# A change to a kernel

A Trainium2 kernel in Tile. Each change is traced through the code before it is run; then its result is given, and at the end why.

## The inputs

From the reference program:

~~~python
D_MODEL = 1024
BATCH = 1
SEQ = 1024
DEPTH = 1
DEC_BATCH = 8
DEC_SEQ = 1
PAST_LEN = 4096
PAGE_SIZE = 128
N_HEADS_A = 8
HEAD_DIM_A = 64
D_ATTN = N_HEADS_A * HEAD_DIM_A
DILATED_PATTERNS = ((128, 1), (512, 4), (2048, 16))
MAX_WINDOW = 2048
NUM_BUCKETS = 32
MAX_DISTANCE = 2048
N_HEADS_B = 16
HEAD_DIM_B = 64
D_INNER = N_HEADS_B * HEAD_DIM_B
N_SSM_GROUPS = 2
HEADS_PER_GROUP = N_HEADS_B // N_SSM_GROUPS
D_STATE = 128
CONV_WIDTH = 4
SSD_CHUNK = 128
D_XBC = D_INNER + 2 * N_SSM_GROUPS * D_STATE
D_MIX = D_ATTN + D_INNER
D_IN_PROJ = 3 * D_ATTN + D_INNER + D_XBC + N_HEADS_B
N_MEM = 256
N_HEADS_X = 4
HEAD_DIM_X = D_MODEL // N_HEADS_X
D_FF = ((8 * D_MODEL // 3 + 127) // 128) * 128
EPS = 1e-6
NEG_INF = -1e30
kernel_name = "hymba_dilated_ssd_macaron_step"
~~~

The reference program's inputs, by name, type and shape:

~~~text
x_prompt: float32 [1, 1024, 1024]
x_sample: float32 [8, 1, 1024]
cache_win_k: float32 [1, 8, 2048, 8, 64]
cache_win_v: float32 [1, 8, 2048, 8, 64]
cache_conv: float32 [1, 8, 3, 1536]
state_ssm: float32 [1, 8, 16, 64, 128]
cache_mem_k: float32 [1, 8, 256, 4, 256]
cache_mem_v: float32 [1, 8, 256, 4, 256]
mem_prompt: float32 [1, 256, 1024]
rel_bias: float32 [32, 8]
g_ffn1: float32 [1, 1024]
w1_gate: float32 [1, 1024, 2816]
w1_up: float32 [1, 1024, 2816]
w1_down: float32 [1, 2816, 1024]
g_mix: float32 [1, 1024]
w_in: float32 [1, 1024, 4112]
conv_w: float32 [1, 4, 1536]
conv_b: float32 [1, 1536]
dt_bias: float32 [1, 16]
a_log: float32 [1, 16]
d_skip: float32 [1, 16]
g_ssm: float32 [1, 1024]
w_out: float32 [1, 1536, 1024]
g_mem: float32 [1, 1024]
w_ck: float32 [1, 1024, 1024]
w_cv: float32 [1, 1024, 1024]
g_cross: float32 [1, 1024]
w_cq: float32 [1, 1024, 1024]
w_co: float32 [1, 1024, 1024]
g_ffn2: float32 [1, 1024]
w2_gate: float32 [1, 1024, 2816]
w2_up: float32 [1, 1024, 2816]
w2_down: float32 [1, 2816, 1024]
g_final: float32 [1024]
~~~

## The kernel

This version passes the check below. Parts that the changes do not touch are left out, as marked.

~~~python
import math
from contextlib import ExitStack, nullcontext
import numpy as np
import concourse.bass as bass
import concourse.tile as tile
from concourse import mybir
from concourse._compat import with_exitstack
F32 = mybir.dt.float32
F32R = mybir.dt.float32r
I32 = mybir.dt.int32
AF = mybir.ActivationFunctionType
OP = mybir.AluOpType
PSUM = bass.MemoryType.PSUM
DRAM = bass.MemoryType.DRAM
SEQ = 1024
NDEC = 8
T = SEQ + NDEC
DM = 1024
DFF = 2816
KD = DM // 128
EPS = 1e-6
NEG = -1e30
TGS = ((0, 344), (344, 344), (688, 344))
NTT = SEQ // 128
# ... lines 25 to 33 left out
def _shape_constants():
# ... lines 35 to 45 left out
    bd64 = ((r64 % 8)[:, None] == (np.arange(512) // 64)[None]).astype(np.float32)
    g64 = ((r64 // 8)[:, None] == np.arange(8)[None]).astype(np.float32)
    return {"hot": hot, "lnc": lncb, "bd64": bd64, "g64": g64}
@with_exitstack
def tile_step(ctx, tc, a, o, dbg=None):
# ... lines 51 to 54 left out
    dp = pool(name="scratch", bufs=1, space=DRAM)
    tp = pool(name="temps", bufs=2)
    rp = pool(name="rows", bufs=1)
    wp = pool(name="weights", bufs=3)
# ... lines 59 to 61 left out
    def A(name, dt=F32R):
        return ap.tile([128, T], dt, name=name, tag="A", bufs=16)
    def X(k, name="x", dt=F32):
        tag, bufs = (("x1", 4), ("x1", 4), ("x2", 2), ("x3", 2))[k // 2]
        return xp.tile([128, T], dt, name=name, tag=tag, bufs=bufs)
    def H(tag, name, dt=F32):
        return hp_.tile([128, 1040], dt, name=name, tag=tag, bufs=3)
    def tmp(name, tag=None, shape=(128, 344), dt=F32, bufs=None):
        return tp.tile(list(shape), dt, name=name, tag=tag or name, bufs=bufs)
    def sq_():
        return tmp("sq", bufs=4)
    def acc_():
        return tmp("acc", bufs=3)
    def tap(name, tiles, rows=128):
        if name in dbg:
            for i, t in enumerate(tiles):
                nc.sync.dma_start(dbg[name][i * rows:(i + 1) * rows], t)
    ip = cp.tile([128, 128], I32, name="ip")
    nc.gpsimd.iota(ip, pattern=[[1, 128]], base=0, channel_multiplier=-1)
    ident = cp.tile([128, 128], F32, name="ident")
    nc.vector.tensor_scalar(ident, ip, 0.0, None, op0=OP.is_equal)
# ... lines 83 to 86 left out
    one_g = cp.tile([128, 1], F32, name="one_g")
    nc.vector.memset(one_g, 1.0 / 512)
    st = {"weng": nc.vector}
    def boost():
        return tc.high_priority(offset=st["off"]) if st.get("off") else nullcontext()
    def phase(es, side="left", **pools):
        for key, bufs in pools.items():
            st["n"] = st.get("n", 0) + 1
            st[key] = es.enter_context(tc.tile_pool(name=f"{key}{st['n']}", bufs=bufs, side=side,
                                                    reuse_waits="tile"))
    pp = pool(name="psum", bufs=1, space=PSUM)
    def PD(name="pd"):
        return pp.tile([128, 512], F32, name=name, tag="d", bufs=3)
    def PT(name="pt"):
        return pp.tile([128, 4, 128], F32, name=name, tag="t", bufs=2)
    def PO(name="po"):
        return pp.tile([128, 512], F32, name=name, tag="o", bufs=1)
    flat = lambda p: p.rearrange("p a b -> p (a b)")
# ... lines 105 to 121 left out
    def gain(name, k):
        c = cols[name] + k
        return gv[:, c:c + 1]
    def rstd(out, ms):
        pn, n = out.shape
        v, y, w = (tmp(nm, shape=(128, 4), bufs=4)[:pn, :n] for nm in ("rs_v", "rs_y", "rs_w"))
        nc.vector.tensor_scalar(v, ms, EPS, None, op0=OP.add)
        nc.vector.tensor_scalar(w.bitcast(I32), v.bitcast(I32), 1, None, op0=OP.logical_shift_right)
        nc.vector.tensor_scalar(y.bitcast(I32), w.bitcast(I32), -1.0, float(0x5f3759df), op0=OP.mult, op1=OP.add)
        for i in range(3):
            nc.vector.scalar_tensor_tensor(w, y, -0.5, y, op0=OP.mult, op1=OP.mult)
            nc.vector.tensor_mul(w, w, v)
            nc.vector.scalar_tensor_tensor(out if i == 2 else y, w, 1.5, y, op0=OP.add, op1=OP.mult)
    QS = (0, 115, 229)
    def rstd_row(acc, one):
        p = PT("prow")
        pf = flat(p)
        for j, q in enumerate(QS):
            nc.tensor.matmul(pf[:115, 400 + j:401 + j], acc[:, q:q + 115], one, start=True, stop=True)
        c = tmp("rs_c", shape=(128, 4), bufs=4)
        rstd(c[:115, :3], pf[:115, 400:403])
        for j, q in enumerate(QS):
            nc.tensor.transpose(pf[:, q:q + 115], c[:115, j:j + 1].to_broadcast([115, 128]), ident[:115, :115])
        return pf[:, :344]
    def norm(g):
        return {"g": g, "xh": [A(f"xh{k}") for k in range(KD)], "xl": [A(f"xl{k}") for k in range(KD)],
                "acc": [acc_() for _ in TGS], "r": rp.tile([128, T], F32, name="r", tag="r")}
    def nstat(N, x, k, ti):
        t0, n = TGS[ti]
        s = slice(t0, t0 + n)
        acc = N["acc"][ti]
# ... lines 153 to 158 left out
    def nsplit(N, x, k, ti):
        t0, n = TGS[ti]
# ... lines 161 to 164 left out
    def wload(src, tags=("wh", "wl"), eng=None):
        with boost():
            own = tags[0] == "wh"
            raw = wp.tile([128, 1040], F32, name="wr", tag="wr", bufs=2)
            w = src.shape[1] * (src.shape[2] if len(src.shape) == 3 else 1)
            dst = raw[:, :w]
            if len(src.shape) == 3:
                dst = dst.rearrange("p (k c) -> p k c", c=src.shape[2])
            nc.sync.dma_start(dst, src)
            q = wp if own else st["dp"]
            hi = q.tile([128, 1024], F32R, name=tags[0], tag=tags[0], bufs=2 if own else 3)
            lo = q.tile([128, 1024], F32R, name=tags[1], tag=tags[1], bufs=2 if own else 3)
            nc.scalar.copy(hi[:, :w], raw[:, :w])
            e = eng or st["weng"]
            e.tensor_sub(lo[:, :w], raw[:, :w], hi[:, :w].bitcast(F32))
        return hi, lo
    def blk(W, k, n=128):
        return W[0][:, k * n:(k + 1) * n], W[1][:, k * n:(k + 1) * n]
    def dense(ps, prods):
        last, i = len(prods) * 3 - 1, 0
        for (wh, wl), (h, l) in prods:
            for w, v in ((wh, h), (wh, l), (wl, h)):
                nc.tensor.matmul(ps, w, v, start=i == 0, stop=i == last)
# ... lines 188 to 194 stand in the diff
            HH = {}
            for m in range(m0, m0 + c):
                G = first[0] if m == 0 else wload(cols_of(wg, m * 128))
                U = first[1] if m == 0 else wload(cols_of(wu, m * 128))
                hh, hl = H("ha", "hh", F32R)[:, :T], H("hb", "hl", F32R)[:, :T]
                HH[m] = (hh, hl)
                for t0, n in TGS:
                    s = slice(t0, t0 + n)
                    V = [(xh[k][:, s], xl[k][:, s]) for k in range(KD)]
                    pg = PD("pg")
                    dense(pg[:, :n], [(blk(G, k), V[k]) for k in range(KD)])
                    g1 = tmp("g1")
                    nc.vector.tensor_mul(g1, pg[:, :n], r[:, s])
                    nc.scalar.activation(g1, g1, AF.Silu)
                    pu = PD("pu")
                    dense(pu[:, :n], [(blk(U, k), V[k]) for k in range(KD)])
                    u1 = tmp("u1")
                    nc.vector.tensor_mul(u1, pu[:, :n], r[:, s])
# ... lines 213 to 218 stand in the diff
                s = slice(t0, t0 + n)
                for b in range(KD):
                    pd = PD("pd")
                    dense(pd[:, :n], [(blk(D[m], b), (HH[m][0][:, s], HH[m][1][:, s])) for m in range(m0, m0 + c)])
                    nc.vector.scalar_tensor_tensor(x[b][:, s], pd[:, :n], 0.5, x[b][:, s], op0=OP.mult, op1=OP.add)
                    if end:
                        fin(b, ti)
            m0 += c
# ... lines 227 to 232 stand in the diff
    r_scr = dp.tile([8, RP], F32, name="r_scr")
    u_scr = dp.tile([8, 128, RP], F32, name="u_scr")
    bd_scr = dp.tile([64, 385], F32, name="bd_scr")
    qd_scr = dp.tile([3, 8, 512], F32, name="qd_scr")
    sd_scr = dp.tile([8, 8], F32, name="sd_scr")
    dd_scr = dp.tile([32, 8], F32, name="dd_scr")
    bc_scr = dp.tile([2, 8, 256], F32, name="bc_scr")
    cq_scr = dp.tile([4, 8, 256], F32, name="cq_scr")
    mk_scr = dp.tile([DM, 256], F32, name="mk_scr")
    mv_scr = dp.tile([256, DM], F32, name="mv_scr")
    ph = ExitStack()
    phase(ph, dp=3)
    x = [X(k, f"x{k}") for k in range(KD)]
    N = norm("g_ffn1")
# ... lines 247 to 249 left out
    first = None
    for t3 in range(3):
        tiles = []
# ... lines 253 to 257 left out
        if t3 == 0:
            first = [wload(cols_of(a[w][0], 0)) for w in ("w1_gate", "w1_up")]
# ... lines 260 to 273 left out
        for t, n, xin in tiles:
            jk = st["dp"].tile([128, DM], F32, name="xjk", tag="dl")
# ... lines 276 to 281 left out
    hv = cp.tile([128, 2, 5, 6], F32, name="hv")
    gcv = gv[:, c0:c0 + 60].rearrange("p (i m) -> p i m", m=12)
    for g in range(2):
        for d, m, n in ((0, 4 * g, 4), (4, 8 + g, 1), (5, 10 + g, 1)):
            nc.vector.tensor_scalar(hv[:, g, :, d:d + n], gcv[:, :, m:m + n], 0.5, None, op0=OP.mult)
    rel = cp.tile([32, 8], F32, name="rel")
    nc.scalar.dma_start(rel, a["rel_bias"])
    for c in range(0, RP, 288):
        cs = slice(c, c + 288)
        hot, lnc, rb = acc_()[:32, :288], acc_()[:8, :288], sq_()[:8, :288]
        nc.scalar.dma_start(hot, a["hot"][:, cs])
        nc.scalar.dma_start(lnc, a["lnc"][:, cs])
# ... lines 294 to 296 left out
        nc.sync.dma_start(r_scr[:, cs], rb)
    for h in range(8):
        nc.sync.dma_start(u_scr[h], r_scr[h:h + 1].broadcast_to([128, RP]))
    rel8 = cp.tile([32, 8, 8], F32, name="rel8")
    nc.vector.tensor_copy(rel8, rel[:, None, :].to_broadcast([32, 8, 8]))
    for c, n in ((0, 192), (192, 193)):
        hot, rb = acc_()[:32, :n], sq_()[:64, :n]
        nc.scalar.dma_start(hot, a["hot"][:, RP + c:RP + c + n])
        p = PO("prb")
# ... lines 306 to 318 stand in the diff
    mx = ExitStack()
    phase(mx, mp=1)
    mp = st["mp"]
    st["weng"] = nc.gpsimd
    pre = ExitStack()
    def proj(N, W, evac, name="pj"):
        for t0, n in TGS:
            s = slice(t0, t0 + n)
            p = PD(name)
            dense(p[:, :n], [(blk(W, k), (N["xh"][k][:, s], N["xl"][k][:, s])) for k in range(KD)])
            with boost():
                evac(p[:, :n], s, n)
    r = M["r"]
    def qkv(hp):
        tag = "hb" if hp % 2 else "ha"
        q32, k32, v32 = (H(tag, nm)[:, :T] for nm in ("q32", "k32", "v32"))
        for i, (dst, sc) in enumerate(((q32, 0.125), (k32, 1.0), (v32, 1.0))):
            W = wload(cols_of(w_in, i * 512 + hp * 128))
            def ev(p, s, n, dst=dst, sc=sc):
                nc.vector.scalar_tensor_tensor(dst[:, s], p, sc, r[:, s], op0=OP.mult, op1=OP.mult)
            proj(M, W, ev, "pqkv")
        pd8 = PT("pd8")
        for i, v in enumerate((q32, k32, v32)):
            nc.tensor.transpose(pd8[:8, i], v[:, SEQ:T], ident)
        for i, n in ((0, 2), (2, 1)):
            c8 = acc_()[:8, :n * 128]
            nc.vector.tensor_copy(c8, flat(pd8)[:8, i * 128:(i + n) * 128])
# ... lines 346 to 361 stand in the diff
    wdt = pq.tile([128, KD, 16], F32, name="wdt")
    nc.sync.dma_start(wdt, cols_of(w_in, 4096, 16))
    wdr = pq.tile([128, KD, 32], F32R, name="wdr")
    nc.scalar.copy(wdr[:, :, 0:16], wdt)
    nc.vector.tensor_sub(wdr[:, :, 16:32], wdt, wdr[:, :, 0:16].bitcast(F32))
    dtb = pq.tile([128, 16], F32, name="dtb")
    nc.scalar.dma_start(dtb, a["dt_bias"].broadcast_to([128, 16]))
    alg = pq.tile([128, 16], F32, name="alg")
    nc.scalar.dma_start(alg, a["a_log"].broadcast_to([128, 16]))
    nal = mp.tile([128, 16], F32, name="nal")
    nc.scalar.activation(nal, alg, AF.Exp)
    nc.vector.tensor_scalar(nal, nal, -1.0, None, op0=OP.mult)
    dtk = mp.tile([128, 9, 16], F32, name="dtk")
    nc.vector.memset(dtk, 0.0)
    dfm = pq.tile([32, T], F32, name="dfm")
    for t0, n in TGS:
        s = slice(t0, t0 + n)
        p = PD("pdt")
        for i, v in enumerate(M["xh"] + M["xl"]):
            nc.tensor.matmul(p[:32, :n], wdr[:, i % KD, :], v[:, s], start=i == 0, stop=i == 2 * KD - 1)
# ... lines 382 to 396 left out
    nc.scalar.activation(e_, e_, AF.Exp, scale=-1.0)
# ... lines 398 to 433 left out
    at = ExitStack()
    phase(at, tq=1)
    tq = st["tq"]
    SL = lambda name, bufs, dt=F32: tq.tile([128, 1024], dt, name=name, tag=name, bufs=bufs)
    def attention(hp, q32, k32, v32):
# ... lines 439 to 454 left out
        for e in range(2):
# ... lines 456 to 469 left out
            for b in range(NTT):
# ... lines 471 to 479 left out
                nm = tmp("nm", shape=(128, 1), bufs=4)
# ... lines 481 to 485 left out
                th, tl = SL("th", 1, F32R), SL("tl", 1, F32R)
                for c in range(0, b + 1, 4):
# ... lines 488 to 492 left out
                    pf = flat(p)[:, :n * 128]
                    nc.scalar.copy(th[:, ss], pf)
                    nc.vector.tensor_sub(tl[:, ss], pf, th[:, ss].bitcast(F32))
# ... lines 496 to 498 left out
                for j in range(b + 1):
                    vc = slice(j * 128 + e * 64, j * 128 + e * 64 + 64)
                    kc = slice(j * 128, j * 128 + 128)
                    for i, (vv, tt) in enumerate(((vh, th), (vh, tl), (vl, th))):
                        nc.tensor.matmul(oc, vv[:, vc], tt[:, kc], start=j == 0 and i == 0, stop=j == b and i == 2)
                if b % 2:
                    og = acc_()[:64, :256]
                    nc.scalar.copy(og, po[:64, (b % 4 - 1) * 128:(b % 4 + 1) * 128])
                    nc.sync.dma_start(o_scr[h * 64:(h + 1) * 64, (b - 1) * 128:(b + 1) * 128], og)
    starts = []
    for hp in range(4):
        attention(hp, *heads[hp])
        starts.append(st["ps"])
        st["off"] = OFFA
        if hp < 3:
# ... lines 514 to 525 stand in the diff
    for i in range(2):
        nc.sync.dma_start(qk8[:8, i * 512:(i + 1) * 512], qd_scr[i])
    sd = tmp("sd", shape=(8, 8), bufs=1)
    nc.vector.tensor_mul(qk8[:8, :512], qk8[:8, :512], qk8[:8, 512:1024])
    nc.vector.tensor_reduce(sd, qk8[:8, :512].rearrange("b (h d) -> b h d", d=64), mybir.AxisListType.X, OP.add)
    nc.sync.dma_start(sd_scr, sd)
    def window(cache, b, j):
        dil = PATTERNS[j][1]
        return cache[0, b, 2048 - 128 * dil::dil].rearrange("p h d -> p (h d)")
    sc = mp.tile([128, 3, 64], F32, name="sc")
    hd = lambda t: t.rearrange("p (h d) -> p h d", d=64)
    for b in range(NDEC):
        ka, kb = H("hb", "ka"), H("hb", "kb")
        qb, k0, k12 = ka[:, :512], ka[:, 512:1024], kb[:, :1024]
        nc.sync.dma_start(qb, qd_scr[0, b:b + 1].broadcast_to([128, 512]))
        for j, dst in enumerate((k0, kb[:, :512], kb[:, 512:1024])):
# ... lines 542 to 545 left out
        nc.vector.tensor_reduce(sc[:, 0, b * 8:b * 8 + 8], hd(k0), mybir.AxisListType.X, OP.add)
# ... lines 547 to 559 left out
    nc.vector.tensor_scalar(nm64[:, 0:1], nm64[:, 0:1], -1.0, None, op0=OP.mult)
    nc.scalar.activation(S64, S64, AF.Exp, bias=nm64[:, 0:1], accum_out=nm64[:, 1:2])
    nc.vector.reciprocal(nm64[:, 1:2], nm64[:, 1:2])
    nc.vector.tensor_scalar(S64, S64, nm64[:, 1:2], None, op0=OP.mult)
    pz = [X(6, "pz"), X(7, "pz")]
    pzj = [t[:, i * 512:(i + 1) * 512].rearrange("p (b c) -> p b c", c=64) for t, i in ((pz[0], 0), (pz[0], 1), (pz[1], 0))]
    nc.vector.memset(pz[0][:, :1024], 0.0)
    nc.vector.memset(pz[1][:, :512], 0.0)
    p = PT("ppz")
    for j in range(3):
        nc.tensor.transpose(p[:, j, :64], S64[:, j * 128:(j + 1) * 128], ident[:64, :64])
    for j in range(3):
        diag = bass.AP(tensor=pzj[j].tensor, offset=pzj[j].offset, ap=[pzj[j].ap[0], [72, 8], [1, 8]])
        nc.vector.tensor_copy(diag, p[:, j, :64].rearrange("p (b h) -> p b h", h=8))
    g64 = cp.tile([64, 8], F32, name="g64")
    nc.scalar.dma_start(g64, a["g64"])
    gs = tmp("gs", shape=(64, 8), bufs=1)
    nc.vector.tensor_scalar(gs, g64, S64[:, 384:385], None, op0=OP.mult)
    p = PT("pgs")
    nc.tensor.transpose(p[:8, 0, :64], gs, ident[:64, :64])
    gsT = tmp("gsT", shape=(8, 64), bufs=1)
# ... lines 581 to 639 stand in the diff
                                                              ap=[[0, 64], [2, 8]]))
    hst = [None, None]
    b64 = lambda t, n=8: t[:, :, None].to_broadcast([128, n, 64])
    b128 = lambda t: t[:, None, :].to_broadcast([128, 8, 128])
    v8 = lambda t, n: t.rearrange("p (h n) -> p h n", n=n)
    def ssd(g, c):
        ck = slice(c * 128, (c + 1) * 128)
        B, C = xc[8 + g], xc[10 + g]
        hs = slice(g * 8, g * 8 + 8)
        bc = H("hb", "bc")[:, :1024]
        nc.sync.dma_start(bc, bass.AP(tensor=acs_scr.tensor, offset=acs_scr[c * 16 + g * 8].offset, ap=[[0, 128], [1, 1024]]))
        ac = acs[:, c, hs]
        E = sp.tile([128, 1024], F32, name="E", tag="E", bufs=2)
        for h in range(8):
            nc.scalar.activation(E[:, h * 128:(h + 1) * 128], bc[:, h * 128:(h + 1) * 128], AF.Relu, scale=-1.0,
                                 bias=ac[:, h:h + 1])
        nc.scalar.activation(E, E, AF.Exp, scale=-1.0)
        last = v8(bc, 128)[:, :, 127]
        dcy = tmp("dcy", shape=(128, 8), bufs=2)
# ... lines 659 to 686 left out
        py = PO("py")
        for j in range(4):
            for part in range(2 if c else 1):
                for e in range(2):
                    h = 2 * j + e
                    l = xd[j // 2][:, (h % 4) * 64:(h % 4 + 1) * 64] if part == 0 else hst[g][:, h * 64:(h + 1) * 64]
                    rr = E if part == 0 else bc
                    nc.tensor.matmul(py[e * 64:(e + 1) * 64, j * 128:(j + 1) * 128], l, rr[:, h * 128:(h + 1) * 128],
                                     start=part == 0, stop=part == 1 or not c, skip_group_check=True)
        for j in range(4):
            m = 4 * g + j
            nc.vector.scalar_tensor_tensor(xc[m][:, ck], xc[m][:, ck], dsk[:, m:m + 1], py[:, j * 128:(j + 1) * 128],
                                           op0=OP.mult, op1=OP.add)
        hn = sp.tile([128, 512], F32, name="hn", tag="hn", bufs=3)
# ... lines 701 to 703 left out
        else:
            nc.scalar.copy(hn, pst)
        hst[g] = hn
    def state_out(g):
        p = PT("phs")
        for j in range(4):
            nc.tensor.transpose(p[:, j], hst[g][:, j * 128:(j + 1) * 128], ident)
        sg = sp.tile([128, 1024], F32, name="hsg", tag="E", bufs=2)[:, :512].rearrange("p (j n) -> p j n", n=128)
        nc.scalar.copy(sg, p)
        st["late"] = nc.sync.dma_start(o[5][0, 0, g * 8:g * 8 + 8].rearrange("(j e) p n -> (e p) j n", e=2), sg).ins
# ... lines 714 to 735 stand in the diff
    cct = mp.tile([128, 6, NDEC, 3], F32, name="cct")
    ct = mp.tile([128, 6, NDEC], F32, name="ct")
    dtx = mp.tile([128, 4, NDEC], F32, name="dtx")
    yd = mp.tile([128, 4, NDEC], F32, name="yd")
    def dec_conv(g):
        cc_ = H("hb", "cch")[:24, :768]
        src = a["cache_conv"][0].rearrange("b i c -> (b i) c")
        for d, c, n in ((0, g * 512, 512), (512, 1024 + g * 128, 128), (640, 1280 + g * 128, 128)):
            nc.sync.dma_start(cc_[:, d:d + n], src[:, c:c + n])
        pf = flat(PT("pcc"))
        for m in range(6):
            nc.tensor.transpose(pf[:, m * 24:(m + 1) * 24], cc_[:, m * 128:(m + 1) * 128], ident[:24, :24])
        nc.vector.tensor_copy(cct.rearrange("p m b i -> p (m b i)"), pf[:, :144])
        wb = lambda i: hv[:, g, i, :, None].to_broadcast([128, 6, NDEC])
        xd = xcd[:, g]
        nc.vector.tensor_mul(xd, rawd[:, g], wb(4))
# ... lines 752 to 761 left out
        bcT = sq_()[:8, :256]
        nc.vector.tensor_copy(bcT, flat(p)[:8, :256])
        nc.sync.dma_start(bc_scr[g], bcT)
    def dec_ssm(g, b0):
        sv = H("hb", "sv")[:, :1024].rearrange("p (b j n) -> p b j n", b=2, n=128)
        hs = slice(g * 8, g * 8 + 8)
        for u in range(2):
            b = b0 + u
            nc.sync.dma_start(sv[:, u], a["state_ssm"][0, b, hs].rearrange("(j e) p n -> (e p) j n", e=2))
            bb = acc_()[:, :256]
            nc.sync.dma_start(bb, bc_scr[g, b:b + 1].broadcast_to([128, 256]))
            for j in range(4):
                t1 = tmp("t1", shape=(128, 128), bufs=2)
                nc.vector.tensor_scalar(t1, bb[:, :128], dtx[:, j, b:b + 1], None, op0=OP.mult)
                nc.vector.scalar_tensor_tensor(sv[:, u, j], sv[:, u, j], ddb[:, 1, g * 4 + j, b:b + 1], t1,
                                               op0=OP.mult, op1=OP.add)
                nc.vector.tensor_tensor_reduce(t1, sv[:, u, j], bb[:, 128:], 1.0, 0.0, OP.mult, OP.add, yd[:, j, b:b + 1])
            nc.sync.dma_start(o[11][0, b, hs].rearrange("(j e) p n -> (e p) j n", e=2), sv[:, u])
    def dec_out(g):
        nc.vector.tensor_mul(dtx, xcd[:, g, 0:4], dsk[:, g * 4:g * 4 + 4, None].to_broadcast([128, 4, NDEC]))
# ... lines 782 to 913 stand in the diff
        for m in range(KD):
            nsplit(N, x, m, ti)
    tap("x2", x)
    sp_.close()
    mx.close()
    w_cq, w_co = a["w_cq"][0], a["w_co"][0]
    r = N["r"]
    cc = ExitStack()
    phase(cc, cq=1)
    cq = st["cq"]
    acts = [None] * KD
    for h in range(4):
        qh = [H("ha", "qh", F32R)[:, :T] for _ in range(2)]
        ql = [H("hb", "ql", F32R)[:, :T] for _ in range(2)]
        cqd = cq.tile([8, 256], F32, name="cqd", tag="cqd", bufs=2)
        for d in range(2):
            W = wload(cols_of(w_cq, h * 256 + d * 128))
            def ev(p, s, n, d=d):
                q = tmp("g1")
                nc.vector.scalar_tensor_tensor(q, p, 1.0 / 16, r[:, s], op0=OP.mult, op1=OP.mult)
# ... lines 934 to 969 left out
        for mt in range(2):
# ... lines 971 to 976 left out
        nc.scalar.activation(S8, pf, AF.Exp, bias=nm8[:, 0:1], accum_out=nm8[:, 1:2])
# ... lines 978 to 982 left out
        for mt in range(2):
            nc.tensor.transpose(p[:, mt, :8], S8[:, mt * 128:(mt + 1) * 128], ident[:8, :8])
        for mt in range(2):
# ... lines 986 to 988 left out
        for b0 in (0, 4):
            for mt in range(2):
                vt = cached(a["cache_mem_v"], b0, mt)
# ... lines 992 to 1003 left out
        else:
            for d in range(2):
                h_, l_ = (t[:, SEQ:T] for t in acts[6 + d])
                nc.scalar.copy(h_, p[:, d, :8])
                nc.vector.tensor_sub(l_, p[:, d, :8], h_.bitcast(F32))
        for hf in range(2):
            pr = X(4, "cpr")[:, :1024].rearrange("p (j m) -> p j m", m=256)
            for tt in range(2):
# ... lines 1012 to 1019 left out
                nm = tmp("cnm", shape=(128, 2), bufs=4)
# ... lines 1021 to 1028 left out
            th = X(0, "cth", F32R)[:, :1024].rearrange("p (m t) -> p m t", t=512)
# ... lines 1030 to 1036 left out
            for d in range(2):
# ... lines 1038 to 1044 left out
                cs = slice(hf * 512, (hf + 1) * 512)
# ... lines 1046 to 1050 left out
                else:
                    h_, l_ = (t[:, cs] for t in acts[6 + d])
# ... lines 1053 to 1055 left out
    first = wload(cols_of(w_co, 0))
# ... lines 1057 to 1059 left out
    for k in range(6):
        ot = wp.tile([128, 1040], F32, name="cot", tag="wr", bufs=2)[:, :T]
        nc.sync.dma_start(ot, co_scr[k * 128:(k + 1) * 128])
        acts[k] = h_, l_ = A("coh"), A("col")
        nc.scalar.copy(h_, ot)
        nc.vector.tensor_sub(l_, ot, h_.bitcast(F32))
    N = norm("g_ffn2")
    for m in range(KD):
        W = first if m == 0 else wload(cols_of(w_co, m * 128))
        for ti, (t0, n) in enumerate(TGS):
# ... lines 1070 to 1076 left out
    first = [wload(cols_of(a[w][0], 0)) for w in ("w2_gate", "w2_up")]
    for ti in range(3):
# ... lines 1079 to 1081 left out
    phase(ph, dp=3)
# ... lines 1083 to 1085 left out
    def fin2(b, ti):
        t0, n = TG3[ti]
        s = slice(t0, t0 + n)
        if b == 0:
            sqs[ti] = ap.tile([128, T], F32, name="fsq", tag="A", bufs=16)
        acc = sqs[ti][:, :n]
# ... lines 1092 to 1136 left out
def kernel(**inputs):
# ... lines 1138 to 1148 left out
    for i, (shape, dtype) in enumerate(_OUTS):
        outs.append(nc.dram_tensor(f"out_{i}_dram", shape, mybir.dt.from_np(np.dtype(dtype)), kind="ExternalOutput").ap())
# ... lines 1151 to 1154 left out
~~~

## The check

Each version is built for the chip and then run in the instruction-level simulator with its race detector on. The run must end, and the outputs must be finite and agree with the reference within bounds. A version can fail by a data race, a semaphore race, a deadlock, NaN or inf, wrong values, a read of memory that it has not written, or a refusal by the build. The simulator fills memory that was never written with NaN and refuses most reads of bytes that still belong to an earlier tile. Tile gives a tile its slot at its first write; tiles of one tag take their slots in the order in which the code first writes them, while other ready work may be reordered; a deadlock over slots is found when the kernel is built.

## Change 1, to the kernel above

~~~diff
--- before.py
+++ after.py
@@ -188,7 +188,7 @@
                 i += 1
     def cols_of(w, c, n=128):
         return w.rearrange("(k p) n -> p k n", p=128)[:, :, c:c + n]
-    def ffn(x, N, wg, wu, wd, first, fin, chunks=(3, 3, 3, 3, 3, 3, 2, 2), last_tgs=TGS):
+    def ffn(x, N, wg, wu, wd, first, fin, chunks=(3, 3, 3, 3, 3, 3, 2, 2), last_tgs=TGS, mid=None):
         m0 = 0
         xh, xl, r = N["xh"], N["xl"], N["r"]
         for c in chunks:
@@ -213,6 +213,8 @@
                     nc.vector.tensor_mul(u1, u1, g1)
                     nc.scalar.copy(hh[:, s], u1)
                     nc.vector.tensor_sub(hl[:, s], u1, hh[:, s].bitcast(F32))
+                if mid:
+                    mid(m)
             D = {m: wload(wd[m * 128:(m + 1) * 128], ("dh", "dl")) for m in range(m0, m0 + c)}
             end = m0 + c == DFF // 128
             for ti, (t0, n) in enumerate(last_tgs if end else TGS):
@@ -227,6 +229,7 @@
     x_scr = dp.tile([DM, T], F32, name="x_scr")
     x2_scr = dp.tile([DM, T], F32, name="x2_scr")
     z_scr = dp.tile([DM, T], F32, name="z_scr")
+    xbc_scr = dp.tile([1536, SEQ], F32, name="xbc_scr")
     o_scr = dp.tile([512, T], F32, name="o_scr")
     co_scr = dp.tile([768, T], F32, name="co_scr")
     acs_scr = dp.tile([128, 128], F32, name="acs_scr")
@@ -306,13 +309,74 @@
         nc.tensor.matmul(p[:64, :n], rel8.rearrange("p b h -> p (b h)"), hot, start=True, stop=True)
         nc.scalar.copy(rb, p[:64, :n])
         nc.sync.dma_start(bd_scr[:, c:c + n], rb)
+    mT = [st["dp"].tile([128, 1024], F32R, name="mT", tag=tag).rearrange("p (k m) -> p k m", m=256)
+          for tag in ("dh", "dh", "dl", "dl")]
+    mTh, mTl = (lambda k: mT[k // 4][:, k % 4]), (lambda k: mT[2 + k // 4][:, k % 4])
+    for t in range(2):
+        mt = H("hb" if t else "ha", "mt")[:, :DM]
+        nc.sync.dma_start(mt, a["mem_prompt"][0, t * 128:(t + 1) * 128])
+        ms, rm = tmp("ms", shape=(128, 1), bufs=2), tmp("rm", shape=(128, 1), bufs=2)
+        jk = st["dp"].tile([128, DM], F32, name="mjk", tag="dl")
+        nc.scalar.activation(jk, mt, AF.Square, scale=1.0 / 32, accum_out=ms)
+        rstd(rm, ms)
+        nc.vector.tensor_scalar(mt, mt, rm, None, op0=OP.mult)
+        for hf in range(2):
+            p = PT("pmt")
+            for j in range(4):
+                k = hf * 4 + j
+                nc.tensor.transpose(p[:, j], mt[:, k * 128:(k + 1) * 128], ident)
+            for j in range(4):
+                k = hf * 4 + j
+                d = slice(t * 128, (t + 1) * 128)
+                nc.scalar.activation(mTh(k)[:, d], p[:, j], AF.Copy, scale=gain("g_mem", k))
+                nc.vector.scalar_tensor_tensor(mTl(k)[:, d], p[:, j], gain("g_mem", k), mTh(k)[:, d].bitcast(F32),
+                                               op0=OP.mult, op1=OP.subtract)
+    w_ck, w_cv = a["w_ck"][0], a["w_cv"][0]
+    def mem_k(m):
+        W = wload(cols_of(w_ck, m * 128))
+        p = PD("pmk")
+        dense(p[:, :256], [(blk(W, k), (mTh(k), mTl(k))) for k in range(KD)])
+        mk32 = sq_()[:, :256]
+        nc.scalar.copy(mk32, p[:, :256])
+        nc.sync.dma_start(mk_scr[m * 128:(m + 1) * 128], mk32)
+        p = PT("pmkt")
+        for t in range(2):
+            nc.tensor.transpose(p[:, t], mk32[:, t * 128:(t + 1) * 128], ident)
+        mkt = acc_()[:, :256]
+        nc.scalar.copy(mkt, flat(p)[:, :256])
+        nc.sync.dma_start(o[6][0, 0].rearrange("(t p) h d -> p t (h d)", p=128)[:, :, m * 128:(m + 1) * 128],
+                          mkt.rearrange("p (t d) -> p t d", d=128))
+    def mem_v(q4):
+        Ws = [wload(w_cv[i * 512:(i + 1) * 512].rearrange("(k p) n -> p k n", p=128)[:, :, q4 * 256:(q4 + 1) * 256])
+              for i in range(2)]
+        for t in range(2):
+            p = PD("pmv")
+            i = 0
+            for k in range(KD):
+                wh_, wl_ = blk(Ws[k // 4], k % 4, 256)
+                mh_, ml_ = mTh(k)[:, t * 128:(t + 1) * 128], mTl(k)[:, t * 128:(t + 1) * 128]
+                for l_, r_ in ((mh_, wh_), (mh_, wl_), (ml_, wh_)):
+                    nc.tensor.matmul(p[:, :256], l_, r_, start=i == 0, stop=i == 23)
+                    i += 1
+            mv32 = sq_()[:, :256]
+            nc.scalar.copy(mv32, p[:, :256])
+            rows, cs = slice(t * 128, (t + 1) * 128), slice(q4 * 256, (q4 + 1) * 256)
+            nc.sync.dma_start(o[7][0, 0].rearrange("m h d -> m (h d)")[rows, cs], mv32)
+            nc.sync.dma_start(mv_scr[rows, cs], mv32)
+    def mid1(m):
+        if m == 0:
+            for i in range(KD):
+                mem_k(i)
+        if m == 1:
+            for i in range(4):
+                mem_v(i)
     M = norm("g_mix")
     def fin1(b, ti):
         nsplit(M, x, b, ti)
         nstat(M, x, b, ti)
         if ti == 2:
             nc.sync.dma_start(x_scr[b * 128:(b + 1) * 128], x[b])
-    ffn(x, N, a["w1_gate"][0], a["w1_up"][0], a["w1_down"][0], first, fin1)
+    ffn(x, N, a["w1_gate"][0], a["w1_up"][0], a["w1_down"][0], first, fin1, mid=mid1)
     tap("x1", x)
     ph.close()
     w_in = a["w_in"][0]
@@ -346,16 +410,37 @@
             nc.sync.dma_start(qd_scr[i:i + n, :, hp * 128:(hp + 1) * 128].rearrange("i b c -> b i c"),
                               c8.rearrange("b (i c) -> b i c", c=128))
         return q32, k32, v32
-    def z_block(m):
-        W = wload(cols_of(w_in, 1536 + m * 128))
+    rawd = mp.tile([128, 2, 6, NDEC], F32, name="rawd")
+    def conv_block(m):
+        W = wload(cols_of(w_in, 2560 + m * 128))
+        gg, mi = (m // 4, m % 4) if m < 8 else (m % 2, 4 + (m >= 10))
+        hw = lambda i: hv[:, gg, i + 1, mi:mi + 1]
+        prev = [None]
         def ev(p, s, n):
-            zr = tmp("g1")
-            nc.vector.scalar_tensor_tensor(zr, p, 0.5, r[:, s], op0=OP.mult, op1=OP.mult)
-            th = tmp("u1")
-            nc.scalar.activation(th, zr, AF.Tanh)
-            nc.vector.scalar_tensor_tensor(th, th, 1.0, zr, op0=OP.add, op1=OP.mult)
-            nc.sync.dma_start(z_scr[m * 128:(m + 1) * 128, s], th)
-        proj(M, W, ev, "pzz")
+            raw = tq.tile([128, 347], F32, name="xr", tag="xr", bufs=2)
+            if s.start:
+                nc.vector.tensor_copy(raw[:, 0:3], prev[0][:, 344:347])
+            else:
+                nc.vector.memset(raw[:, 0:3], 0.0)
+            prev[0] = raw
+            nc.vector.tensor_mul(raw[:, 3:347], p, r[:, s])
+            c = min(n, SEQ - s.start)
+            cv, th = tmp("g1")[:, :c], tmp("u1")[:, :c]
+            nc.scalar.activation(cv, raw[:, 3:3 + c], AF.Identity, scale=hw(3), bias=hv[:, gg, 0, mi:mi + 1])
+            for i in range(3):
+                nc.vector.scalar_tensor_tensor(cv, raw[:, i:i + c], hw(i), cv, op0=OP.mult, op1=OP.add)
+            nc.scalar.activation(th, cv, AF.Tanh)
+            nc.vector.scalar_tensor_tensor(cv, th, 1.0, cv, op0=OP.add, op1=OP.mult)
+            nc.sync.dma_start(xbc_scr[m * 128:(m + 1) * 128, s.start:s.start + c], cv)
+            if c < n:
+                nc.vector.tensor_copy(rawd[:, gg, mi], raw[:, 3 + c:3 + n])
+                q = PD("pcv")
+                nc.tensor.transpose(q[:11, :128], raw[:, c:c + 11], ident)
+                cvo = tq.tile([16, 128], F32, name="cvo", tag="cvo", bufs=2)[:11]
+                nc.scalar.copy(cvo, q[:11, :128])
+                nc.sync.dma_start(o[4][0, 0][:, m * 128:(m + 1) * 128], cvo[0:3])
+                nc.sync.dma_start(o[10][0, :, 2, m * 128:(m + 1) * 128], cvo[3:11])
+        proj(M, W, ev, "pxbc")
     heads = {0: qkv(0)}
     phase(pre, pq=1)
     pq = st["pq"]
@@ -514,12 +599,15 @@
             heads[hp + 1] = qkv(hp + 1)
         st["off"] = 0
     st["off"] = OFFA
-    for hp, ms in ((1, (0, 1)), (2, (2, 3, 4)), (3, (5, 6, 7))):
+    for hp, ms in ((0, (8, 10)), (1, (0, 1)), (2, (2, 3, 9)), (3, (11, 4, 5, 6, 7))):
         with tc.issue_after(starts[hp]):
             for m in ms:
-                z_block(m)
+                conv_block(m)
     st["off"] = 0
     at.close()
+    sp_ = ExitStack()
+    phase(sp_, sp=1)
+    sp = st["sp"]
     for i, out in ((1, o[8]), (2, o[9])):
         nc.sync.dma_start(out[0, :, 0].rearrange("b h d -> b (h d)"), qd_scr[i])
     qk8 = H("hb", "qk8")
@@ -581,59 +669,42 @@
     nc.vector.tensor_copy(gsT, p[:8, 0, :64])
     v8_ = H("hb", "v8")
     nc.sync.dma_start(v8_[:8, :512], qd_scr[2])
-    pod = pp.tile([128, 1024], F32, name="pod", tag="S", bufs=1)
-    nc.tensor.matmul(pod[:64, :512], gsT, v8_[:8, :512], start=True, stop=False)
-    for i in range(12):
-        vt = H("hb", "vt")
+    pod = PD("pod")
+    nc.tensor.matmul(pod[:64], gsT, v8_[:8, :512], start=True, stop=False)
+    def pod_step(i):
+        vt = X(4, "vt")
         for u in range(2):
             b, j = divmod(i * 2 + u, 3)
             vs = vt[:, u * 512:(u + 1) * 512]
             nc.sync.dma_start(vs, window(a["cache_win_v"], b, j))
-            nc.tensor.matmul(pod[:64, :512], pzj[j][:, b], vs, start=False, stop=i * 2 + u == 23)
-    bo = H("hb", "bo")
-    bd64, od = bo[:64, :512], bo[:64, 512:1024]
-    nc.sync.dma_start(bd64, a["bd64"])
-    nc.vector.tensor_mul(od, pod[:64, :512], bd64)
-    p = PT("pod2")
-    for hp in range(4):
-        nc.tensor.matmul(p[:, hp, :8], od[:, hp * 128:(hp + 1) * 128], g64, start=True, stop=True)
-    odT = tmp("odT", shape=(128, 4, 8), bufs=1)
-    nc.vector.tensor_copy(odT, p[:, :, :8])
-    for hp in range(4):
-        nc.sync.dma_start(o_scr[hp * 128:(hp + 1) * 128, SEQ:T], odT[:, hp])
-    sp_ = ExitStack()
-    phase(sp_, sp=1)
-    sp = st["sp"]
+            nc.tensor.matmul(pod[:64], pzj[j][:, b], vs, start=False, stop=i * 2 + u == 23)
+    def pod_end():
+        bo = H("hb", "bo")
+        bd64, od = bo[:64, :512], bo[:64, 512:1024]
+        nc.sync.dma_start(bd64, a["bd64"])
+        nc.vector.tensor_mul(od, pod[:64], bd64)
+        p = PT("pod2")
+        for hp in range(4):
+            nc.tensor.matmul(p[:, hp, :8], od[:, hp * 128:(hp + 1) * 128], g64, start=True, stop=True)
+        odT = tmp("odT", shape=(128, 4, 8), bufs=1)
+        nc.vector.tensor_copy(odT, p[:, :, :8])
+        for hp in range(4):
+            nc.sync.dma_start(o_scr[hp * 128:(hp + 1) * 128, SEQ:T], odT[:, hp])
     xc = [None] * 12
-    rawd = mp.tile([128, 2, 6, NDEC], F32, name="rawd")
+    NS = 8
     xcd = mp.tile([128, 2, 6, NDEC], F32, name="xcd")
-    def conv_block(m):
-        W = wload(cols_of(w_in, 2560 + m * 128))
-        gg, mi = (m // 4, m % 4) if m < 8 else (m % 2, 4 + (m >= 10))
-        raw = H("ha", "raw")[:, :3 + T]
-        nc.vector.memset(raw[:, 0:3], 0.0)
+    def conv_in(m):
+        xm = xc[m] = X(m, f"xs{m}") if m < 8 else sp.tile([128, T], F32, name=f"bc{m}", tag="bc4", bufs=3)
+        nc.sync.dma_start(xm[:, :SEQ], xbc_scr[m * 128:(m + 1) * 128])
+    def z_block(m):
+        W = wload(cols_of(w_in, 1536 + m * 128))
         def ev(p, s, n):
-            nc.vector.tensor_mul(raw[:, s.start + 3:s.stop + 3], p, r[:, s])
-        proj(M, W, ev, "pxbc")
-        with boost():
-            nc.vector.tensor_copy(rawd[:, gg, mi], raw[:, 3 + SEQ:3 + T])
-            p = PD("pcv")
-            nc.tensor.transpose(p[:11, :128], raw[:, SEQ:SEQ + 11], ident)
-            cvo = sq_()[:11, :128]
-            nc.scalar.copy(cvo, p[:11, :128])
-            nc.sync.dma_start(o[4][0, 0][:, m * 128:(m + 1) * 128], cvo[0:3])
-            nc.sync.dma_start(o[10][0, :, 2, m * 128:(m + 1) * 128], cvo[3:11])
-            xm = xc[m] = X(m, f"xs{m}") if m < 8 else sp.tile([128, T], F32, name=f"bc{m}", tag="bc4", bufs=4)
-            cv = xm[:, :SEQ]
-            hw = lambda i: hv[:, gg, i + 1, mi:mi + 1]
-            nc.scalar.activation(cv, raw[:, 3:3 + SEQ], AF.Identity, scale=hw(3), bias=hv[:, gg, 0, mi:mi + 1])
-            for i in range(3):
-                nc.vector.scalar_tensor_tensor(cv, raw[:, i:i + SEQ], hw(i), cv, op0=OP.mult, op1=OP.add)
-            for c in (0, 344, 688):
-                n = min(344, SEQ - c)
-                th = sq_()[:, :n]
-                nc.scalar.activation(th, cv[:, c:c + n], AF.Tanh)
-                nc.vector.scalar_tensor_tensor(cv[:, c:c + n], th, 1.0, cv[:, c:c + n], op0=OP.add, op1=OP.mult)
+            zr, th = sq_(), sq_()
+            nc.vector.scalar_tensor_tensor(zr, p, 0.5, r[:, s], op0=OP.mult, op1=OP.mult)
+            nc.scalar.activation(th, zr, AF.Tanh)
+            nc.vector.scalar_tensor_tensor(th, th, 1.0, zr, op0=OP.add, op1=OP.mult)
+            nc.sync.dma_start(z_scr[m * 128:(m + 1) * 128, s], th)
+        proj(M, W, ev, "pzz")
     dsk = mp.tile([128, 8], F32, name="dsk")
     for e in range(2):
         nc.scalar.dma_start(dsk[e * 64:(e + 1) * 64], bass.AP(tensor=a["d_skip"].tensor, offset=a["d_skip"].offset + e,
@@ -714,22 +785,20 @@
     def gate(g, ti):
         t0, n = TGS[ti]
         s = slice(t0, t0 + n)
-        acc = None
-        for j in range(4):
-            m = 4 * g + j
-            zt = acc_()
-            nc.sync.dma_start(zt, z_scr[m * 128:(m + 1) * 128, s])
-            nc.gpsimd.tensor_mul(xc[m][:, s], xc[m][:, s], zt)
-            q = sq_()
-            nc.scalar.activation(q, xc[m][:, s], AF.Square)
-            if j:
-                nc.gpsimd.tensor_add(acc, acc, q)
-            else:
-                acc = q
-        rg = rstd_row(acc, one_g)
-        for j in range(4):
-            m = 4 * g + j
-            nc.vector.tensor_mul(xc[m][:, s], xc[m][:, s], rg)
+        zs = []
+        for u in range(2):
+            zt = H("ha", "zt")[:, :2 * n].rearrange("p (j t) -> p j t", t=n)
+            m = 4 * g + 2 * u
+            nc.sync.dma_start(zt, z_scr[m * 128:(m + 2) * 128, s].rearrange("(j p) t -> p j t", p=128))
+            for j in range(2):
+                nc.gpsimd.tensor_mul(xc[m + j][:, s], xc[m + j][:, s], zt[:, j])
+                nc.scalar.activation(zt[:, j], xc[m + j][:, s], AF.Square)
+            zs.append(zt)
+        nc.gpsimd.tensor_add(zs[0], zs[0], zs[1])
+        acc = zs[0][:, 0]
+        nc.gpsimd.tensor_add(acc, acc, zs[0][:, 1])
+        nc.scalar.copy(rg[g][:, s], rstd_row(acc, one_g))
+        for m in range(4 * g, 4 * g + 4):
             nc.scalar.activation(yh[m][:, s], xc[m][:, s], AF.Copy, scale=gain("g_ssm", m))
             nc.vector.scalar_tensor_tensor(yl[m][:, s], xc[m][:, s], gain("g_ssm", m), yh[m][:, s].bitcast(F32),
                                            op0=OP.mult, op1=OP.subtract)
@@ -782,132 +851,92 @@
         nc.vector.tensor_add(yd, yd, dtx)
         for j in range(4):
             nc.vector.tensor_copy(xc[4 * g + j][:, SEQ:T], yd[:, j])
-    yh, yl = [None] * 8, [None] * 8
+    yh, yl, rg = [None] * 8, [None] * 8, [None] * 2
     for m in (8, 10, 0, 1, 2, 3):
-        conv_block(m)
+        conv_in(m)
+    PB = ((0, 1, 2, 3), (4, 5, 6), (7, 8, 9), (10, 11))
     dec_conv(0)
     for c in range(NTT):
+        if c < len(PB):
+            for i in PB[c]:
+                pod_step(i)
         ssd(0, c)
+        if c == len(PB) - 1:
+            pod_end()
         if c % 2:
             dec_ssm(0, c - 1)
     dec_out(0)
     state_out(0)
+    for m in (9, 11, 4, 5, 6, 7):
+        conv_in(m)
     st["off"] = OFFB
-    for m in (9, 11, 4, 5, 6, 7):
-        conv_block(m)
+    for m in range(4):
+        z_block(m)
     st["off"] = 0
-    nc.sync.dma_start(o[10][0, :, 0:2], a["cache_conv"][0, :, 1:3])
-    mts = []
-    for t in range(2):
-        mt = wp.tile([128, 1040], F32, name="mt", tag="wr", bufs=2)[:, :DM]
-        nc.sync.dma_start(mt, a["mem_prompt"][0, t * 128:(t + 1) * 128])
-        ms, rm = tmp("ms", shape=(128, 3), bufs=2), tmp("rm", shape=(128, 1), bufs=2)
-        for hf in range(2):
-            nc.scalar.activation(PD("pjk"), mt[:, hf * 512:(hf + 1) * 512], AF.Square, scale=1.0 / 32, accum_out=ms[:, hf:hf + 1])
-        nc.vector.tensor_add(ms[:, 2:3], ms[:, 0:1], ms[:, 1:2])
-        rstd(rm, ms[:, 2:3])
-        nc.vector.tensor_scalar(mt, mt, rm, None, op0=OP.mult)
-        mts.append(mt)
-    mT = [A("mT", F32R)[:, :1024].rearrange("p (k m) -> p k m", m=256) for _ in range(4)]
-    mTh, mTl = (lambda k: mT[k // 4][:, k % 4]), (lambda k: mT[2 + k // 4][:, k % 4])
-    for t, mt in enumerate(mts):
-        for hf in range(2):
-            p = PD("pmt").rearrange("p (a b) -> p a b", b=128)
-            for j in range(4):
-                k = hf * 4 + j
-                nc.tensor.transpose(p[:, j], mt[:, k * 128:(k + 1) * 128], ident)
-            for j in range(4):
-                k = hf * 4 + j
-                d = slice(t * 128, (t + 1) * 128)
-                nc.scalar.activation(mTh(k)[:, d], p[:, j], AF.Copy, scale=gain("g_mem", k))
-                nc.vector.scalar_tensor_tensor(mTl(k)[:, d], p[:, j], gain("g_mem", k), mTh(k)[:, d].bitcast(F32),
-                                               op0=OP.mult, op1=OP.subtract)
-    mw = A("mw", F32)
-    nc.vector.memset(mw[:, 1024:T], 0.0)
-    mws = [0]
-    def mslot():
-        mws[0] = (mws[0] + 1) % 4
-        return mw[:, mws[0] * 256:mws[0] * 256 + 256]
     dec_conv(1)
-    for m in range(8):
-        yh[m], yl[m] = A(f"yh{m}"), A(f"yl{m}")
     for c in range(NTT):
+        if c == NS:
+            for m in range(4, 8):
+                z_block(m)
         ssd(1, c)
-        if c == 1:
-            gate(0, 0)
-        if c == 3:
-            gate(0, 1)
-            gate(1, 0)
-        if c == 5:
-            gate(0, 2)
-            gate(1, 1)
         if c % 2 == 0:
             dec_ssm(1, c)
+    if NS >= NTT:
+        for m in range(4, 8):
+            z_block(m)
     dec_out(1)
     state_out(1)
-    gate(1, 2)
-    tap("ygn", xc[:8])
-    w_ck, w_cv = a["w_ck"][0], a["w_cv"][0]
-    for m in range(KD):
-        W = wload(cols_of(w_ck, m * 128))
-        p = PD("pmk")
-        dense(p[:, :256], [(blk(W, k), (mTh(k), mTl(k))) for k in range(KD)])
-        mk32 = mslot()
-        nc.scalar.copy(mk32, p[:, :256])
-        nc.sync.dma_start(mk_scr[m * 128:(m + 1) * 128], mk32)
-        p = PD("pmkt").rearrange("p (a b) -> p a b", b=128)
-        for t in range(2):
-            nc.tensor.transpose(p[:, t], mk32[:, t * 128:(t + 1) * 128], ident)
-        mkt = mslot()
-        nc.scalar.copy(mkt, flat(p)[:, :256])
-        nc.sync.dma_start(o[6][0, 0].rearrange("(t p) h d -> p t (h d)", p=128)[:, :, m * 128:(m + 1) * 128],
-                          mkt.rearrange("p (t d) -> p t d", d=128))
-    for q4 in range(4):
-        Ws = [wload(w_cv[i * 512:(i + 1) * 512].rearrange("(k p) n -> p k n", p=128)[:, :, q4 * 256:(q4 + 1) * 256])
-              for i in range(2)]
-        for t in range(2):
-            p = PD("pmv")
-            i = 0
-            for k in range(KD):
-                wh_, wl_ = blk(Ws[k // 4], k % 4, 256)
-                mh_, ml_ = mTh(k)[:, t * 128:(t + 1) * 128], mTl(k)[:, t * 128:(t + 1) * 128]
-                for l_, r_ in ((mh_, wh_), (mh_, wl_), (ml_, wh_)):
-                    nc.tensor.matmul(p[:, :256], l_, r_, start=i == 0, stop=i == 23)
-                    i += 1
-            mv32 = mslot()
-            nc.scalar.copy(mv32, p[:, :256])
-            rows, cs = slice(t * 128, (t + 1) * 128), slice(q4 * 256, (q4 + 1) * 256)
-            nc.sync.dma_start(o[7][0, 0].rearrange("m h d -> m (h d)")[rows, cs], mv32)
-            nc.sync.dma_start(mv_scr[rows, cs], mv32)
+    nc.sync.dma_start(o[10][0, :, 0:2], a["cache_conv"][0, :, 1:3])
     w_out = a["w_out"][0]
-    def wout(m):
-        return (wload(w_out[:512].rearrange("(k p) n -> p k n", p=128)[:, :, m * 128:(m + 1) * 128]),
-                wload(w_out[512:].rearrange("(k p) n -> p k n", p=128)[:, :, m * 128:(m + 1) * 128]))
-    first = wout(0)
-    x = [X(k, f"x{k}") for k in range(KD)]
-    for k in range(KD):
-        nc.sync.dma_start(x[k], x_scr[k * 128:(k + 1) * 128])
+    big = lambda nm: sp.tile([128, T], F32R, name=nm, tag="bc4", bufs=3)
+    rg[0] = sp.tile([128, T], F32, name="rg0", tag="rg0", bufs=1)
+    for m in range(4):
+        yh[m], yl[m] = A(f"yh{m}"), A(f"yl{m}")
+    for ti in range(3):
+        gate(0, ti)
     oh, ol = [], []
     for k in range(4):
         ot = wp.tile([128, 1040], F32, name="ot", tag="wr", bufs=2)[:, :T]
-        with tc.issue_after(st["late"]):
-            nc.sync.dma_start(ot, o_scr[k * 128:(k + 1) * 128])
-        tap(f"o{k}", [ot])
-        h_, l_ = (H(tag, nm, F32R)[:, :T] if k < 3 else sp.tile([128, T], F32R, name=nm, tag="bc4", bufs=4)
-                  for nm, tag in (("oh", "ha"), ("ol", "hb")))
+        nc.sync.dma_start(ot, o_scr[k * 128:(k + 1) * 128])
+        h_, l_ = A("oh"), A("ol")
         nc.scalar.copy(h_, ot)
         nc.vector.tensor_sub(l_, ot, h_.bitcast(F32))
         oh.append(h_)
         ol.append(l_)
-    acts = list(zip(oh + yh, ol + yl))
+    x = [None] * KD
+    def wout_a(m):
+        W = wload(w_out[:1024].rearrange("(k p) n -> p k n", p=128)[:, :, m * 128:(m + 1) * 128])
+        x[m] = X(m, f"x{m}")
+        nc.sync.dma_start(x[m], x_scr[m * 128:(m + 1) * 128])
+        for t0, n in TGS:
+            s = slice(t0, t0 + n)
+            p = PD("pwo")
+            dense(p[:, :n], [(blk(W, k), (oh[k][:, s], ol[k][:, s])) for k in range(4)])
+            nc.vector.tensor_add(x[m][:, s], x[m][:, s], p[:, :n])
+            p = PD("pwa")
+            dense(p[:, :n], [(blk(W, 4 + k), (yh[k][:, s], yl[k][:, s])) for k in range(4)])
+            t_ = sq_()
+            nc.vector.tensor_mul(t_, p[:, :n], rg[0][:, s])
+            nc.gpsimd.tensor_add(x[m][:, s], x[m][:, s], t_)
+    for m in range(4):
+        wout_a(m)
+    for m in range(4, 8):
+        yh[m], yl[m] = (H(tag, nm, F32R)[:, :T] if m < 7 else big(nm) for nm, tag in (("yh", "ha"), ("yl", "hb")))
+    rg[1] = big("rg1").bitcast(F32)
+    for ti in range(3):
+        gate(1, ti)
+    for m in range(4, 8):
+        wout_a(m)
     N = norm("g_cross")
     for m in range(KD):
-        W0, W1 = first if m == 0 else wout(m)
+        W = wload(w_out[1024:].rearrange("(k p) n -> p k n", p=128)[:, :, m * 128:(m + 1) * 128])
         for ti, (t0, n) in enumerate(TGS):
             s = slice(t0, t0 + n)
-            p = PD("pwo")
-            dense(p[:, :n], [(blk(W0, k) if k < 4 else blk(W1, k - 4), (acts[k][0][:, s], acts[k][1][:, s])) for k in range(12)])
-            nc.vector.tensor_add(x[m][:, s], x[m][:, s], p[:, :n])
+            p = PD("pwb")
+            dense(p[:, :n], [(blk(W, k), (yh[4 + k][:, s], yl[4 + k][:, s])) for k in range(4)])
+            t_ = sq_()
+            nc.vector.tensor_mul(t_, p[:, :n], rg[1][:, s])
+            nc.gpsimd.tensor_add(x[m][:, s], x[m][:, s], t_)
             nstat(N, x, m, ti)
         nc.sync.dma_start(x2_scr[m * 128:(m + 1) * 128], x[m])
     for ti in range(3):
~~~

### Trace

1. Hunks in order.
- `ffn` gains `mid`, called after each `m`, before the `D` loads on tags dh/dl.
- New DRAM scratch `xbc_scr` [1536, 1024].
- Memory normalisation moves ahead of `ffn`: `mT` becomes four tiles of pool `st["dp"]` on tags dh, dh, dl, dl; `mt` on ha/hb; `jk` ("mjk") on tag dl; PSUM tag t. `mem_k` and `mem_v` run from `mid1` and use wh/wl, d, t, sq, acc.
- `conv_block` moves into the attention phase: `xr` (2 slots) and `cvo` in `tq`, g1/u1, `pcv` on tag d, `rawd` in `mp`.
- The `issue_after` list now runs twelve conv blocks; pool `sp` opens earlier.
- `pod` moves from tag S to tag d; `vt` moves to x2; new `conv_in` with bc4 at 3 slots; `z_block` uses sq.
- `gate` uses ha tiles and writes `rg`.
- The tail is reordered: `pod_step` among the `ssd` calls, and `w_out` in three parts.

2. Slot count of tag dl. `phase(ph, dp=3)` opens the pool with `bufs=3`. `mT` and `mjk` pass no `bufs`, so they take 3. `wload` with tags dh/dl gives `bufs=2 if own else 3`, also 3. The counts agree. Each tile is 1024 × 4 B = 4 KiB per partition, so the slot size does not grow. The earlier `xjk` tiles on dl are junk outputs ahead of this block in the printed code.

3. First writes on dl, run by hand. `mTl(k)` is `mT[2 + k // 4]`.
- t=0: `activation(jk, mt, AF.Square, ...)` writes jk0, which takes slot 1.
- t=0, hf=0, k=0..3: `scalar_tensor_tensor(mTl(k)[:, d], ...)` first writes mT[2], which takes slot 2.
- t=0, hf=1, k=4..7: first write of mT[3], which takes slot 3.
- t=1: jk1 needs a fourth slot.

Does jk1 wait on something that waits on it? jk0 has one accessor, its own Square, and no reader of its bytes. Its release depends on that instruction alone, so jk1 takes slot 1. The t=1 writes to mT[2] and mT[3] land in slots already held. This chain has no cycle.

4. Tag dh and the `D` loads. mT[0] and mT[1] hold 2 of 3 dh slots, and mT[2] and mT[3] hold 2 of 3 dl slots. Chunk 0 has c=3 and needs D[0..2] live together. The last readers of `mT` are the `mem_v` matmuls at m=1, written before `D = {...}`. They need wh/wl and `wr`, not dh/dl. Can a stalled D load block them through `wr` (2 slots)? `wr` tiles are first written in code order, so every `mem_v` raw load gets its slot before D's. The mT slots therefore free without D.

5. wh/wl have 2 slots each. At m=0, `first` holds both until its three token groups finish; `mem_k(0)` comes after them in the code. `mem_v` holds exactly two (`Ws`). Its source is [128, 4, 256], w=1024, and `blk(Ws[k // 4], k % 4, 256)` ends at column 1024. `stop=i == 23` matches 8 × 3 matmuls. `mt` takes one ha and one hb slot, both last read by the `pmt` transposes before `HH` needs three of each.

6. `conv_block` indices. For s.start = 0 and 344, c=344 and `raw[:, i:i + c]` ends at column 346; columns 0:3 come from the memset or from `prev[0][:, 344:347]`. With 2 `xr` slots, raw2 reuses raw0's slot after raw1's copy has read it. For s.start=688, c=336. Column j holds token 685+j, so `raw[:, 336:347]` is tokens 1021..1031, matching `cvo[0:3]` and `cvo[3:11]`. `raw[:, 339:347]` is the 8 decode tokens. The lists (8,10), (0,1), (2,3,9), (11,4,5,6,7) cover all twelve blocks, so `xbc_scr` and `rawd` are fully written before `conv_in` and `dec_conv`. `tq` is bound by the time of the call. `pcv` is written after `p` was last read, so tag d needs no third slot here.

7. `pod` on tag d. It is a live tile and keeps its own bank from `start=True` to `pod_end`, so no other group's first matmul clears its bits. Two d slots remain. Any use of d inside `ssd` is in lines left out.

8. `vt = X(4, "vt")` is tag x2 with 2 slots. `xc[0..3]` are x1 (4 slots) and `pz` is x3. `conv_in(4)` and `conv_in(5)` come after all twelve `vt` tiles. `conv_in(6)` and `conv_in(7)` take x3 after `pod_step(11)` last reads `pzj`. All of those readers are earlier in the code.

9. bc4 with 3 slots. bc8 and bc10 hold two, bc9 takes the third, and bc11 waits for the last reader of bc8 or of bc10 in `ssd(0, 7)`, which is earlier in the code. Later yh[7], yl[7] and rg1 need exactly three, after `ssd(1, 7)`. In `gate(1, 0)` the first-write order is rg1, yh7, yl7. The bc tiles now have columns 1024:1032 unwritten, but so did the old `cv = xm[:, :SEQ]`, and the printed reads use `ck`, which ends at 1024.

10. The ha tag in `gate(1, ·)`. `H` fixes `bufs=3`. `yh[4]`, `yh[5]` and `yh[6]` are `H("ha", "yh", F32R)`, and `zt = H("ha", "zt")` shares that tag. First writes in code order:
- ti=0: zt_a takes slot 1 and zt_b takes slot 2. After the adds and `rstd_row`, the loop writes yh4 (slot 3), then yh5 and yh6. zt_b frees after `tensor_add(zs[0], zs[0], zs[1])` and zt_a after the `rstd_row` matmuls, so both get slots.
- All three ha slots now hold yh4, yh5 and yh6, written only in columns 0:344.
- ti=1: the DMA into the third `zt` needs an ha slot.

Which slot can free? yh4..yh6 are released only after all accessors. These include `activation(yh[m][:, s], xc[m][:, s], ...)` for ti=1, ti=2 and the `pwb` matmuls. The ti=1 write reads `xc[m][:, 344:688]`, which `gpsimd.tensor_mul(xc[m + j][:, s], ..., zt[:, j])` must produce first, and that needs the third `zt`.

11. Can reordering escape this? Same-tag tiles are first written in code order, so the third `zt` cannot take a slot ahead of yh4..yh6. The third `zt` waits for a yh release, and every yh release waits for the third `zt`. The cycle holds on every schedule. In `gate(0, ·)` yh[0..3] are `A` tiles, so the `zt` tiles rotate freely there.

12. Remaining places. Tag A holds yh/yl 0..3 and oh/ol, 16 of 16, after the last `z_block` frees `M`; the `g_cross` tiles follow `wout_a(7)`. `x[0..3]` reuse x1 after `gate(0, 2)`. Deferring the rstd factor until after the matmul is exact, since `rg[g][:, s]` is a per-token factor. `rg[1]` is a float32r tile written through a float32 view and read only by VectorE. Space: `sp` loses one bc4 slot and gains rg0, both 4128 B; `tq` gains 2 × 1388 B plus `cvo`. `sp` now lives beside the decode attention. The total cannot be formed from the printed lines.

13. Weighing. The slot cycle on tag ha between `zt` and yh4..yh6 in `gate(1, 1)` is certain and is found when the kernel is built, before any run-time fault can show. A refusal for space could come earlier but is only possible, not shown. The forecast is a deadlock over slots.

Verdict before the run: it deadlocks (chance of passing: 4 in 100).

### Result

The version deadlocked.

~~~text
DeadlockException: Deadlock detected!
Tile x4_16227 (needed by I-16228, InstDMACopy from kernel.py::910) is waiting for a slot of tag 'x2' of pool 'resid' (bufs=2); all of that tag's slots are held by xs4_13977, xs5_13979.
Tile x6_16423 (needed by I-16424, InstDMACopy from kernel.py::910) is waiting for a slot of tag 'x3' of pool 'resid' (bufs=2); all of that tag's slots are held by xs6_13981, xs7_13983.
Tile zt_16129 (needed by I-16130, InstDMACopy from kernel.py::792) is waiting for a slot of tag 'ha' of pool 'hidden' (bufs=3); all of that tag's slots are held by yh_16074, yh_16076, yh_16078.
Tile wh_16419 (needed by I-16421, InstTensorCopy from kernel.py::177) is waiting for a slot of tag 'wh' (without tag= or offset=, a tile's tag is its name) of pool 'weights' (bufs=2); all of that tag's slots are held by wh_16223, wh_16321.
Tile wr_16633 (needed by I-16634, InstDMACopy from kernel.py::173) is waiting for a slot of tag 'wr' (without tag= or offset=, a tile's tag is its name) of pool 'weights' (bufs=2); all of that tag's slots are held by wr_16417, wr_16515.
Tile pwa_16303 (needed by I-16304, InstMatmult from kernel.py::187) is waiting for a slot of tag 'd' of pool 'psum' (bufs=3); all of that tag's slots are held by pwo_16229, pwo_16259, pwo_16289.
If the tiles on a line above must be live at the same time, raise bufs= for their tag or give some of them another tag.
  line 1180, in kernel: with tile.TileContext(nc, schedule_with_timeline_sim=True) as tc:
~~~

## Trying a fix

Steps 10 and 11 found it: zt_16129, loaded at kernel.py::792, is the third zt in gate(1, ·). Its tag ha (bufs=3) is held by yh_16074, yh_16076 and yh_16078, while the x2, x3, wh, wr and d lines follow from it. A repair must finish every zt before yh4 is first written.

~~~diff
--- before.py
+++ after.py
@@ -799,4 +799,7 @@
         nc.gpsimd.tensor_add(acc, acc, zs[0][:, 1])
         nc.scalar.copy(rg[g][:, s], rstd_row(acc, one_g))
+    def gate_split(g, ti):
+        t0, n = TGS[ti]
+        s = slice(t0, t0 + n)
         for m in range(4 * g, 4 * g + 4):
             nc.scalar.activation(yh[m][:, s], xc[m][:, s], AF.Copy, scale=gain("g_ssm", m))
@@ -895,4 +898,5 @@
     for ti in range(3):
         gate(0, ti)
+        gate_split(0, ti)
     oh, ol = [], []
     for k in range(4):
@@ -926,4 +930,6 @@
     for ti in range(3):
         gate(1, ti)
+    for ti in range(3):
+        gate_split(1, ti)
     for m in range(4, 8):
         wout_a(m)
~~~

All six zt tiles of gate(1, ·) now rotate through ha before yh[4..6] take its three slots, so no zt waits for a yh. On bc4 the order stays rg1, yh7, yl7, three in all. The split reads the same gated xc columns, so values stay. No tile or byte is added. What remains is a fault that the deadlock hid: a space refusal, a race or wrong values elsewhere in the change. A pass is likely. Chance of passing: 84 in 100.

The patched version passed the check.

The pass confirms that the slot cycle is gone and that the forecast's hidden race and value faults did not appear in the check; the patched version was not run on a chip. The patch cures the fault and keeps the change. In code order, group 1's yh and yl writes now follow all three of its gates. "A repair must finish every zt before yh4 is first written" is too strong: tag E, two slots wide enough for `zt`, is another place by the printed lines.

## Why change 1 failed

The rule, from the check's description: a tile gets its slot at its first write, and tiles of one tag are first written in code order. A slot frees only after its tile's last access. Before the change, `gate` loaded `zt` through `acc_()` and kept every yh on tag A. The three long-lived `oh` tiles on ha shared no tag with `zt` and fed no gate.

On a chip. The build stops while the instructions are being ordered, so no program exists and nothing reaches a chip.

The trace in hindsight. The forecast was right, by the cause that the message names: steps 10 and 11 hold and decide the case. Step 7 left the use of tag d inside `ssd` to left-out lines; the message's d line lies behind the `zt` cycle. The space doubt of steps 12 and 13 did not stop the build, and the patched version, which adds no tile, passed the check. Values of the failing version were not run. The trace named no second fault, and the run of the patched version showed none.

To carry over. When a change puts a short-lived tile on the same pool tag as tiles that are filled piece by piece across loop trips, count the slots held at the start of each later trip. If the long-lived tiles hold all `bufs` and each still has an access, a write or a read, that needs the new tile, the build deadlocks.
